# A change to a kernel

A Trainium2 kernel in raw Bass. Each change is traced through the code before it is run; then its result is given, and at the end why.

## The inputs

From the reference program:

~~~python
D_MODEL = 2048
BATCH = 1
SEQ = 512
DEPTH = 1
CHUNK = 64
HEAD_DIM = 128
SWA_Q_HEADS = 8
SWA_KV_HEADS = 2
SWA_GROUP = SWA_Q_HEADS // SWA_KV_HEADS
WINDOW = 128
WINDOW_CHUNKS = WINDOW // CHUNK
FOX_HEADS = 8
Q_BLOCK = 128
ROPE_THETA = 10000.0
D_FF = ((8 * D_MODEL // 3 + 255) // 256) * 256
EPS = 1e-6
NEG_INF = -1e30
SWA_Q_W = SWA_Q_HEADS * HEAD_DIM
SWA_KV_W = SWA_KV_HEADS * HEAD_DIM
FOX_W = FOX_HEADS * HEAD_DIM
IN_WIDTHS = (SWA_Q_W, SWA_KV_W, SWA_KV_W, FOX_W, FOX_W, FOX_W, FOX_HEADS, D_MODEL, D_MODEL)
IN_TOTAL = sum(IN_WIDTHS)
kernel_name = 'hybrid_swa_sink_fox_swiglu_adaln_block'
_drawn_inputs = setup_inputs
def setup_inputs(seed: int = 0) -> dict:
    key = jax.random.key(seed)
    ks = jax.random.split(key, 20)
    L, D = DEPTH, D_MODEL
    def nrm(k, shape, scale):
        return jax.random.normal(k, shape, jnp.float32) * scale
    return {
        'x': nrm(ks[0], (BATCH, SEQ, D), 1.0),
        'c': nrm(ks[1], (BATCH, D), 1.0),
        'w_ada': nrm(ks[2], (L, D, 6 * D), 0.5 * D ** -0.5),
        'b_ada': nrm(ks[3], (L, 6 * D), 0.01),
        'norm1_w': 1.0 + nrm(ks[4], (L, D), 0.02),
        'w_in': nrm(ks[5], (L, D, IN_TOTAL), D ** -0.5),
        'b_forget': 1.0 + nrm(ks[6], (L, FOX_HEADS), 0.5),
        'swa_q_norm_w': 1.0 + nrm(ks[7], (L, HEAD_DIM), 0.02),
        'swa_k_norm_w': 1.0 + nrm(ks[8], (L, HEAD_DIM), 0.02),
        'swa_sinks': nrm(ks[9], (L, SWA_Q_HEADS), 0.5),
        'fox_q_norm_w': 1.0 + nrm(ks[10], (L, HEAD_DIM), 0.02),
        'fox_k_norm_w': 1.0 + nrm(ks[11], (L, HEAD_DIM), 0.02),
        'w_o_swa': nrm(ks[12], (L, SWA_Q_W, D), SWA_Q_W ** -0.5),
        'w_o_fox': nrm(ks[13], (L, FOX_W, D), FOX_W ** -0.5),
        'w_out': nrm(ks[14], (L, D, D), D ** -0.5),
        'norm2_w': 1.0 + nrm(ks[15], (L, D), 0.02),
        'w_ffn_in': nrm(ks[16], (L, D, 2 * D_FF), D ** -0.5),
        'w_ffn_out': nrm(ks[17], (L, D_FF, D), D_FF ** -0.5),
    }
def setup_inputs(seed=0):
    import zlib
    import numpy as np
    out = dict(_drawn_inputs(seed))
    spreads = {}
    factors = {'b_ada': 5.848,
     'norm1_w': 8.0,
     'swa_q_norm_w': 8.0,
     'swa_k_norm_w': 8.0,
     'swa_sinks': 8.0,
     'fox_q_norm_w': 8.0,
     'fox_k_norm_w': 8.0,
     'norm2_w': 8.0}
    for name, (base, spread) in spreads.items():
        noise = np.random.default_rng([zlib.crc32(name.encode()), seed]).standard_normal(out[name].shape)
        drawn = base * np.exp(spread * noise) if base else spread * noise
        out[name] = __import__('jax').numpy.asarray(drawn.astype(out[name].dtype))
    for name, factor in factors.items():
        out[name] = (out[name] * factor).astype(out[name].dtype)
    return out
~~~

## The kernel

This version passes the check below. Parts that the changes do not touch are left out, as marked.

~~~python
from contextlib import ExitStack
import numpy as np
import concourse.bass as bass
from concourse import mybir
P = 128
ALU = mybir.AluOpType
ACT = mybir.ActivationFunctionType
F32 = mybir.dt.float32
F32R = mybir.dt.float32r
D = 2048
S = 512
TB = S // P
KD = D // P
DH = 128
HQ = 8
KVH = 2
GROUP = HQ // KVH
CHUNK = 64
DFF = ((8 * D // 3 + 255) // 256) * 256
EPS = 1e-6
NEG = -1e30
SCALE = DH ** -0.5
# ... lines 23 to 30 left out
IN_TOTAL = G0 + 2 * D
UK = 4
UN = 2 * P
RING = 4
LEAD = 3
GK = 2
G_N = KD // GK
F_R = G_N
A_R, A_N, A_I = F_R + KD // UK, 8, HQ
B_R, B_N, B_I = A_R + A_N * A_I, 8, HQ
C_R, C_N, C_I = B_R + B_N * B_I, 4, D // UN
D_R, D_N, D_I = C_R + C_N * C_I, 8, D // UN // 2
E_R, E_N, E_I = D_R + D_N * D_I, 24, DFF // (UK * P)
STEP = KD // UK
ADA0_STEPS = 2 * D // UN
ADA_A, ADA_C = ADA0_STEPS, ADA0_STEPS + 2 * A_I
ADA_D = ADA_C + C_I
F_U = STEP * ADA0_STEPS
A_U = F_U + KD // UK
B_U = A_U + 2 * A_N * A_I
C_U = B_U + B_N * B_I
D_U = C_U + 2 * C_N * C_I
E_U = D_U + 2 * D_N * D_I
CONST_W = P + 3 * S + 2 * P + HQ
# ... lines 55 to 67 left out
def build_block(nc, x, c, w_ada, b_ada, norm1_w, w_in, b_forget, swa_q_norm_w, swa_k_norm_w,
                swa_sinks, fox_q_norm_w, fox_k_norm_w, w_o_swa, w_o_fox, w_out, norm2_w,
                w_ffn_in, w_ffn_out, consts, out):
    with ExitStack() as ctx:
        def sem(name):
            return ctx.enter_context(nc.semaphore(name))
        T = 4 * S
        arena_base = (nc.sbuf_base + 31) // 32 * 32
        arena_bytes = nc.sbuf_usable_end - arena_base
        def at(name, offset, cols, dt=F32):
            assert offset + 4 * cols <= arena_bytes, (name, offset, cols)
            return nc.alloc_sbuf_tensor_at(name, [P, cols], dt, offset=arena_base + offset)
        H = 0
        STORE = H + 2 * KD * T
        RAW = STORE + 36 * T
        WHI = RAW + RING * 4 * UK * UN
        WLO = WHI + RING * 4 * UK * UN
        SMALL = WLO + RING * 4 * UK * UN
        FORGET = SMALL + 2560
        TAB = FORGET + 2 * T
        WORK = TAB + 2 * T
# ... lines 89 to 92 left out
        w_hi = at("w_hi", WHI, RING * UK * UN, F32R)
        w_lo = at("w_lo", WLO, RING * UK * UN, F32R)
# ... lines 95 to 97 left out
        g_raw = at("g_raw", STORE + 2 * TB * 4 * D, 2 * GK * 4 * P)
# ... lines 99 to 106 left out
        x2 = at("x2", STORE, KD * S)
# ... lines 108 to 127 left out
        ident, ones, mod, bada, vec = (small[n] for n in ("ident", "ones", "mod", "bada", "vec"))
        cact, a1, a2, wy, wx = (small[n] for n in ("cact", "a1", "a2", "wy", "wx"))
        sinks, sel, bf, eps, ss, rr = (small[n] for n in ("sinks", "sel", "bf", "eps", "ss", "rr"))
        colraw, rowmax, negmax, rowsum = (small[n] for n in ("colraw", "rowmax", "negmax", "rowsum"))
        esink, rinv, sinkcol = (small[n] for n in ("esink", "rinv", "sinkcol"))
        fq_rows = at("fq_rows", FORGET, S, F32R)
        fk_rows = at("fk_rows", FORGET + T, S, F32R)
# ... lines 135 to 148 left out
        BW = TAB + T + 8 * P
        logits = at("logits", BW, 10 * P)
        pt = at("pt", BW + 40 * P, 10 * P)
        o_rows = at("o_rows", BW + 40 * P, S)
        gst = at("gst", BW + 80 * P, 2 * S)
        q_fox = at("q_fox", BW + 40 * P, S)
        fq_head = at("fq_head", BW + 40 * P + T, S, F32R)
        q_swa = at("q_swa", BW + 80 * P + T, S)
        gates = at("gates", W4, 4 * S)
        fz = at("fz", STORE + 4 * T, 4 * S)
        bank = [ctx.enter_context(nc.psum_tensor(f"bank{b}", [P, S], F32)) for b in range(8)]
        x_fm = nc.dram_tensor("x_fm", [KD, P, S], F32).ap()
        gate_fm = nc.dram_tensor("gate_fm", [2 * KD, P, S], F32).ap()
        raw_landed = [sem(f"raw_landed{s}") for s in range(RING)]
        hi_done, lo_done, unit_done = sem("hi_done"), sem("lo_done"), sem("unit_done")
        ada_mac, ada_summed, ada_cols = sem("ada_mac"), sem("ada_summed"), sem("ada_cols")
# ... lines 165 to 172 left out
        x_turned, xt_copied, x_spilled, xn_ready = (
            sem("x_turned"), sem("xt_copied"), sem("x_spilled"), sem("xn_ready"))
        h_full, h_hi_done, h_ready = sem("h_full"), sem("h_hi_done"), sem("h_ready")
        act_evicted = sem("act_evicted")
        tab_landed, vec_zeroed, y_rooted, x_rooted = sem("tab_landed"), sem("vec_zeroed"), sem("y_rooted"), sem("x_rooted")
        sink_set, sumsq_zero, a1_step = sem("sink_set"), sem("sumsq_zero"), sem("a1_step")
        f_act, f_dve = sem("f_act"), sem("f_dve")
        y_posts, y_stats, y_chain = sem("y_posts"), sem("y_stats"), sem("y_chain")
        x_posts, x_stats, x_chain = sem("x_posts"), sem("x_stats"), sem("x_chain")
        masks_landed = sem("masks_landed")
        q_copied, fq_done = sem("q_copied"), sem("fq_done")
        s_done, s_stats, negmax_done, p_done, sums_added, rinv_done = (
            sem("s_done"), sem("s_stats"), sem("negmax_done"), sem("p_done"), sem("sums_added"), sem("rinv_done"))
# ... lines 186 to 193 left out
        g_act, u_mul, u_hi_done, u_ready = sem("g_act"), sem("u_mul"), sem("u_hi_done"), sem("u_ready")
        acc_done = sem("acc_done")
# ... lines 196 to 206 left out
        def tile(t, n, width=S):
            if isinstance(n, int):
                return t[:, n * width:(n + 1) * width]
            return t[:, bass.ds(n * width, width)]
        def col(t, n, k=1):
            return t[:, n:n + k] if isinstance(n, int) else t[:, bass.ds(n, k)]
        def unit(t, u):
            return t[:, (u % RING) * UK * UN:(u % RING + 1) * UK * UN]
# ... lines 215 to 220 left out
        after = {id(a): b for a, b in zip((ph_f, ph_a, ph_b, ph_c, ph_d),
                                          (ph_a, ph_b, ph_c, ph_d, ph_e))}
        def ahead(ph, i, j, last):
            j += LEAD
            if j < ph["n"]:
                return ph, i, j
            if not last:
                return ph, i + 1, j - ph["n"]
            if ph is ph_e:
                return None
            return after[id(ph)], 0, j - ph["n"]
        def numbers(ph, i, j):
            k = 2 if ph["ada"] is not None else 1
            u = ph["u"] + k * j
            return ph["r"] + ph["n"] * i + j, u % RING, u // RING + i * (k * ph["n"] // RING)
        def each(eng, n, body):
            if n > 1:
                with eng.Fori(0, n - 1) as i:
                    body(i, False)
            body(n - 1, True)
        fox_blocks = [list(range(qb + 1)) for qb in range(TB)]
        swa_blocks = [list(range(max(qb - 1, 0), qb + 1)) for qb in range(TB)]
        def starts(blocks):
            n, got = 0, []
            for b in blocks:
                got.append(n)
                n += len(b)
            return got
# ... lines 249 to 265 left out
            def load(u, src, width=UN):
                dst = unit(w_raw, u).rearrange("p (k n) -> p k n", k=UK)
                sp.dma_start(dst[:, :, 0:width], src).then_inc(raw_landed[u % RING], 32)
            def load_pair(u, kq, col0, col1):
                dst = unit(w_raw, u).rearrange("p (k n) -> p k n", k=UK)
                for t, c0 in enumerate((col0, col1)):
                    sp.dma_start(dst[:, :, t * P:(t + 1) * P],
                                 w_in_k[:, kq * UK:(kq + 1) * UK, bass.ds(c0, P)]).then_inc(raw_landed[u % RING], 16)
            def load_ada(u, kq, c0):
                load(u, w_ada_k[:, kq * UK:(kq + 1) * UK, bass.ds(c0, UN)])
            def split(r):
                sp.wait_ge(lo_done, r + 1)
            def summed(a):
                sp.wait_ge(ada_mac, UK * (a + 1))
# ... lines 280 to 286 left out
            def load_first(p, slot):
                k0 = p * GK
                rows = w_in_k[:, k0:k0 + GK, KA0:KA0 + 4 * P] if isinstance(p, int) else \
                    w_in_k[:, bass.ds(k0, GK), KA0:KA0 + 4 * P]
                sp.dma_start(g_raw[:, slot * GK * 4 * P:(slot + 1) * GK * 4 * P].rearrange("p (k n) -> p k n", k=GK),
                             rows).then_inc(g_landed[slot], 16)
# ... lines 293 to 363 left out
        def _(pe):
            def gemm(r, slot, hi, lo, k0, banks, first, last, ready=None, reads=None, ks=range(UK)):
                if ks[0] == 0:
                    pe.wait_ge(lo_done, r + 1)
                whi, wlo = unit(w_hi, slot), unit(w_lo, slot)
                for k in ks:
                    if ready is not None:
                        pe.wait_ge(ready, reads(k0 + k))
                    for t, b in enumerate(banks):
                        cols = slice(k * UN + t * P, k * UN + (t + 1) * P)
                        first_k, last_k = first and k == 0, last and k == UK - 1
                        xh, xl = tile(hi, k0 + k), tile(lo, k0 + k)
                        nc.tensor.matmul(bank[b][:], lhsT=whi[:, cols], rhs=xh, start=first_k, stop=False)
                        nc.tensor.matmul(bank[b][:], lhsT=whi[:, cols], rhs=xl, start=False, stop=False)
                        mm = nc.tensor.matmul(bank[b][:], lhsT=wlo[:, cols], rhs=xh, start=False, stop=last_k)
                if ks[-1] == UK - 1:
                    mm.then_inc(unit_done, 1)
            def cols_of_step(s):
                pe.wait_ge(ada_summed, s + 3)
                pe.wait_ge(col_copied, s + 1)
                for t in range(2):
                    mm = nc.tensor.matmul(bank[4][:, t:t + 1], lhsT=ada_sum[:, t * P:(t + 1) * P],
                                          rhs=ones[:, 0:1], start=True, stop=True)
                mm.then_inc(ada_cols, 1)
# ... lines 388 to 425 left out
            def y_post(y, evicted):
                pe.wait_ge(act_evicted, evicted)
                pe.wait_ge(y_stats, y + 1)
                nc.tensor.matmul(bank[6][:], lhsT=ones[:], rhs=tile(sq, 0), start=True, stop=True)
                for tb in range(TB):
                    mm = nc.tensor.transpose(bank[7][:, tb * P:(tb + 1) * P],
                                             sq[:, S + tb * P:S + (tb + 1) * P], ident[:])
                mm.then_inc(y_posts, 1)
# ... lines 434 to 460 left out
            def probabilities(blocks, where, n):
                pe.wait_ge(p_done, n)
                for b in range(sum(len(x) for x in blocks)):
                    bk, cb = where[b]
                    mm = nc.tensor.transpose(bank[bk][:, cb * P:(cb + 1) * P], logits[:, b * P:(b + 1) * P], ident[:])
                mm.then_inc(p_turned, 1)
            def weighted_values(blocks, v0, n):
                pe.wait_ge(pt_act, n)
                pe.wait_ge(pt_dve, n)
                for qb, b0 in enumerate(starts(blocks)):
                    for m, kb in enumerate(blocks[qb]):
                        v = val[:, bass.ds(v0 + kb * P, P)]
                        mm = nc.tensor.matmul(bank[4][:, qb * P:(qb + 1) * P],
                                              lhsT=pt[:, (b0 + m) * P:(b0 + m + 1) * P], rhs=v,
                                              start=m == 0, stop=m == len(blocks[qb]) - 1)
                mm.then_inc(pv_done, 1)
            def turn_output(n):
                pe.wait_ge(o_scaled, n)
                for qb in range(TB):
                    mm = nc.tensor.transpose(bank[5][:, qb * P:(qb + 1) * P], o_rows[:, qb * P:(qb + 1) * P], ident[:])
                mm.then_inc(o_turned, 1)
            pe.wait_ge(y_stats, KVH + HQ + 1)
            pe.wait_ge(col_copied, ADA_C + 1)
            with pe.Fori(0, B_I) as h:
                for j in range(B_N):
# ... lines 486 to 521 left out
                    if j == 7:
                        pe.wait_ge(o_ready, 2 * h + 3)
                        turn_output(2 * h + 2)
            pe.wait_ge(act_evicted, 34)
            with pe.Fori(0, C_I) as i:
                pe.wait_ge(o_ready, 2 * HQ + 2)
                for j in range(C_N):
                    if j == 0:
                        pe.wait_ge(m_step, 6 * i + 2)
                    if j == 2:
                        pe.wait_ge(act_evicted, 35)
                        pe.wait_ge(m_step, 6 * i + 4)
                    hi, lo = ((oa_hi, oa_lo), (of_hi, of_lo))[j // 2]
# ... lines 535 to 545 left out
                         m_ready if j < 4 else None, lambda k: k + 3)
                    if j in (2, 6):
                        cols_of_step(ADA_D + 2 * i + j // 4)
            pe.wait_ge(x2_summed, KD + 2)
            pe.wait_ge(col_copied, ADA_D + 2 * D_I + 1)
            nc.tensor.matmul(bank[4][:], lhsT=ones[:], rhs=sumsq[:], start=True, stop=True).then_inc(r2_sum, 1)
            with pe.Fori(0, E_I) as i:
                waits = [(acc_done, 7, 8), (acc_done, 8, 8), (act_evicted, 36, 2), (u_mul, 2, 4),
                         (act_evicted, 37, 2), (u_mul, 4, 4)] + [(acc_done, 9 + n, 8) for n in range(6)]
                def banks_free(q):
                    s0, n0, step0 = waits[q]
                    pe.wait_ge(s0, i * step0 + n0)
                    return ((2, 3), (0, 1))[q % 2]
                for q in range(4):
                    banks = banks_free(q)
                    for j in range(4 * q, 4 * q + 4):
                        gemm(E_R + E_N * i + j, E_R + j, h_hi, h_lo, UK * (j % 4), banks, j % 4 == 0,
                             j % 4 == 3, h_ready if q == 0 else None, lambda k: KD + k + 3)
                for ks in ((0, 1), (2, 3)):
                    for q in (4, 5):
                        j = 12 + q
                        banks = banks_free(q) if ks[0] == 0 else ((2, 3), (0, 1))[q % 2]
                        gemm(E_R + E_N * i + j, E_R + j, u_hi, u_lo, 0, banks, True, True, u_ready,
                             lambda k: i * UK + k + 1, ks)
                for q in range(6, 12):
                    j = 12 + q
                    gemm(E_R + E_N * i + j, E_R + j, u_hi, u_lo, 0, banks_free(q), True, True)
            for m in range(TB * TB):
                n4, tb = m // TB, m % TB
                if tb == 0:
                    pe.wait_ge(acc_done, 8 * E_I + (2 * n4 + 2 if n4 == 0 else 8))
                if m >= 8:
                    pe.wait_ge((out_copied_a, out_copied_d)[m % 2], (m - 8) // 2 + 1)
                for q in range(TB):
                    f0 = (n4 * TB + q) * S + tb * P
                    mm = nc.tensor.transpose(bank[(m + 4) % 8][:, q * P:(q + 1) * P], x2[:, f0:f0 + P], ident[:])
                mm.then_inc(o_block_turned, 1)
        @block.scalar
        def _(act):
            def split(ph, i, j, last):
                at_ = ahead(ph, i, j, last)
                if at_ is None:
                    return
                r, slot, use = numbers(*at_)
                act.wait_ge(raw_landed[slot], use * 32 + 32)
                if not isinstance(r, int) or r >= RING:
                    act.wait_ge(unit_done, r - RING + 1)
                ws = numbers(at_[0], 0, at_[2])[0] % RING
                n = P if at_[0] is ph_f else UN
                view = [unit(t, s).rearrange("p (k n) -> p k n", k=UK)[:, :, 0:n]
                        for t, s in ((w_raw, slot), (w_hi, ws))]
                nc.scalar.activation(view[1], view[0], ACT.Copy).then_inc(hi_done, 1)
            def copy_cols(s):
                act.wait_ge(ada_cols, s + 2)
                act.wait_ge(mod_ready, s + 1)
                nc.scalar.activation(colraw[:], bank[4][:, 0:2], ACT.Copy).then_inc(col_copied, 1)
# ... lines 602 to 621 left out
            def h_tile(n, k, t, src, a, b, whole):
                act.wait_ge(h_ready, n + 1)
                nc.scalar.activation(tile(whole, t), src, ACT.Identity, scale=a, bias=b).then_inc(h_full, 1)
                act.wait_ge(h_full, n + 1)
                nc.scalar.activation(tile(h_hi, k), tile(whole, t), ACT.Copy).then_inc(h_hi_done, 1)
            with act.Fori(0, G_N // 4) as i:
                for q in range(4):
                    p = 4 * i + q
                    act.wait_ge(g_landed[q % 2], 32 * i + 16 * (q // 2) + 16)
                    nc.scalar.activation(unit(w_hi, q), g_raw[:, (q % 2) * UK * UN:(q % 2 + 1) * UK * UN],
                                         ACT.Copy).then_inc(hi_done, 1)
                    copy_cols(2 * p)
                    copy_cols(2 * p + 1)
# ... lines 635 to 639 left out
            def y_evict(y, b):
                nc.scalar.activation(tile(sq, 0), bank[b][:], ACT.Square)
                nc.scalar.activation(tile(rot, y), bank[b][:], ACT.Copy)
                nc.scalar.activation(tile(sq, 1), bank[b + 1][:], ACT.Copy).then_inc(act_evicted, 1)
            def y_roots(y):
                act.wait_ge(y_posts, y + 1)
                nc.scalar.activation(tile(rs, 0), bank[6][:], ACT.Sqrt, bias=eps[:], scale=1.0 / DH).then_inc(y_rooted, 1)
                nc.scalar.activation(tile(val, y), bank[7][:], ACT.Copy).then_inc(y_stats, 1)
            for j in range(LEAD):
                split(ph_f, 0, j - LEAD, False)
            act.wait_ge(unit_done, G_N)
            y_evict(0, 2)
            for j in range(4):
                split(ph_f, 0, j, True)
                if j == 1:
                    y_roots(0)
                    y_evict(1, 0)
            act.wait_ge(unit_done, F_R + 4)
            act.wait_ge(tab_landed, 16 * 5)
            nc.scalar.activation(fz[0:HQ, 0:S], bank[5][0:HQ, :], ACT.Identity, bias=bf[0:HQ, :]).then_inc(act_evicted, 1)
            def forget():
                act.wait_ge(f_dve, 1)
                nc.scalar.activation(fz[0:HQ, 2 * S:3 * S], fz[0:HQ, S:2 * S], ACT.Exp).then_inc(f_act, 1)
                act.wait_ge(f_act, 1)
                nc.scalar.activation(fz[0:HQ, 3 * S:4 * S], fz[0:HQ, 2 * S:3 * S], ACT.Ln,
                                     bias=ones[0:HQ, 0:1]).then_inc(f_act, 1)
            forget()
            def heads(i, last):
                for j in range(A_N):
                    split(ph_a, i, j, last)
                    if j == 1:
                        act.wait_ge(x_chain, 4 * i + 4)
                        act.wait_ge(y_chain, 6 * i + 6)
                        y_roots(i + 1)
                    if j == 3:
                        copy_cols(ADA_A + 2 * i)
                    if j == 4:
                        act.wait_ge(unit_done, A_R + A_N * i + 4)
                        nc.scalar.activation(tile(sq, 0), bank[2][:], ACT.Square)
                        nc.scalar.activation(tile(sq, 1), bank[3][:], ACT.Square)
                        nc.scalar.activation(tile(qf, i), bank[2][:], ACT.Copy)
                        nc.scalar.activation(tile(kf, i), bank[3][:], ACT.Copy).then_inc(act_evicted, 1)
                    if j == 5:
                        act.wait_ge(x_posts, i + 1)
                        act.wait_ge(y_chain, 6 * i + 12)
                        for t in range(2):
                            nc.scalar.activation(tile(rs, t), bank[4 + t][:], ACT.Sqrt, bias=eps[:],
                                                 scale=1.0 / DH).then_inc(x_stats if t else x_rooted, 1)
                    if j == 7:
                        copy_cols(ADA_A + 2 * i + 1)
                act.wait_ge(unit_done, A_R + A_N * i + 8)
                y_evict(i + KVH, 0)
            each(act, A_I, heads)
            act.wait_ge(x_chain, 4 * A_I + 4)
            act.wait_ge(y_chain, 6 * (KVH + HQ - 1))
            y_roots(KVH + HQ - 1)
            def exponentials(blocks, n, h=None):
                act.wait_ge(negmax_done, n)
                for qb, b0 in enumerate(starts(blocks)):
                    w = slice(b0 * P, (b0 + len(blocks[qb])) * P)
                    ex = nc.scalar.activation(logits[:, w], logits[:, w], ACT.Exp, bias=negmax[:, qb:qb + 1],
                                              accum_out=rowsum[:, qb:qb + 1])
                if h is not None:
                    ex = nc.scalar.activation(esink[:], negmax[:], ACT.Exp, bias=sinkcol[:])
                ex.then_inc(p_done, 1)
            def gate(b, n):
                for t in range(2):
                    g = nc.scalar.activation(tile(gst, t), bank[b + t][:], ACT.Sigmoid)
                g.then_inc(act_evicted, 1)
            def head_pair(h, last):
                for j in range(B_N):
# ... lines 711 to 733 left out
            def merge(i, last):
                for j in range(C_N):
                    split(ph_c, i, j, last)
                    if j == 2:
                        copy_cols(ADA_C + i)
                act.wait_ge(m_step, 6 * i + 12)
                for t in range(2):
                    nc.scalar.activation(tile(h_hi, 2 * i + t), tile(gates, t), ACT.Copy).then_inc(m_hi_done, 1)
            each(act, C_I, merge)
            def project(i, last):
                for j in range(D_N):
                    split(ph_d, i, j, last)
                    if j in (3, 7):
                        copy_cols(ADA_D + 2 * i + j // 4)
                    if j == 4:
                        squares(2 * i)
                squares(2 * i + 1)
            def squares(d):
                act.wait_ge(x2_done, 2 * d + 6)
                act.wait_ge(x2_summed, 2 * d + 2)
                for t in range(2):
                    nc.scalar.activation(tile(sq2, t), tile(x2, 2 * d + t), ACT.Square).then_inc(x2_squared, 1)
# ... lines 756 to 786 left out
        def _(dve):
            v = nc.vector
            def split(ph, i, j, last):
                at_ = ahead(ph, i, j, last)
                if at_ is None:
                    return
                r, slot, use = numbers(*at_)
                dve.wait_ge(hi_done, r + 1)
                ws = numbers(at_[0], 0, at_[2])[0] % RING
                n = P if at_[0] is ph_f else UN
                raw, hi, lo = [unit(t, s).rearrange("p (k n) -> p k n", k=UK)[:, :, 0:n]
                               for t, s in ((w_raw, slot), (w_hi, ws), (w_lo, ws))]
                v.tensor_tensor(lo, raw, hi.bitcast(F32), ALU.subtract).then_inc(lo_done, 1)
                p, ii, jj = at_
                if p["ada"] is not None:
                    acc = ada_acc if p is ph_a else ada_acc2
                    mac(p["ada"] + p["n"] // STEP * ii + jj // STEP, jj % STEP, p["u"] + 2 * jj + 1,
                        ii * (2 * p["n"] // RING), acc, jj // STEP % 2, p is not ph_a)
            def mac(s, kq, u, uses, accs, s_set, strict):
                dve.wait_ge(raw_landed[u % RING], (u // RING + uses) * 32 + 32)
                w = unit(w_raw, u)
                for k in range(UK):
                    acc = accs[:, (2 * s_set + k % 2) * UN:(2 * s_set + k % 2 + 1) * UN]
                    wk, ck = w[:, k * UN:(k + 1) * UN], cact[:, kq * UK + k:kq * UK + k + 1]
                    if kq == 0 and k < 2:
                        if k == 0:
                            dve.wait_ge(ada_summed, s + (2 if strict else 1))
                        v.tensor_scalar(acc, wk, ck, None, ALU.mult).then_inc(ada_mac, 1)
                    else:
                        dve.wait_ge(ada_mac, s * STEP * UK + kq * UK + k - 1)
                        v.scalar_tensor_tensor(out=acc, in0=wk, scalar=ck, in1=acc, op0=ALU.mult,
                                               op1=ALU.add).then_inc(ada_mac, 1)
            v.memset(vecrows[:], 0.0).then_inc(vec_zeroed, 1)
            v.memset(eps[:], EPS)
            v.memset(ones[:], 1.0).then_inc(ones_set, 1)
            dve.wait_ge(vecs_turned, 1)
            v.tensor_copy(vec[:], bank[5][:, 0:64]).then_inc(vecs_copied, 1)
            v.tensor_copy(bada[:], bank[5][:, P:P + 6 * KD]).then_inc(vecs_copied, 1)
            dve.wait_ge(vecs_copied, 2)
            n0 = 3 * KD
            v.tensor_scalar(wy[:, 0:KVH], ones[:, 0:KVH], vec[:, n0 + 1:n0 + 2], None, ALU.mult)
            v.tensor_scalar(wy[:, KVH:KVH + HQ], ones[:, 0:HQ], vec[:, n0:n0 + 1], SCALE, ALU.mult, ALU.mult)
# ... lines 829 to 833 left out
            for tb in range(TB):
                v.tensor_scalar(diag[:, tb * P:(tb + 1) * P], ident[:], rr[:, tb:tb + 1], None,
                                ALU.mult).then_inc(diag_ready, 1)
            dve.wait_ge(cact_done, 1)
            with dve.Fori(0, G_N // 4) as i:
                for q in range(4):
                    p = 4 * i + q
                    for j in range(2 * STEP):
                        mac(2 * p + j // STEP, j % STEP, j, 2 * p, ada_acc, j // STEP, False)
                        if j == STEP - 1:
                            dve.wait_ge(hi_done, p + 1)
                            v.tensor_tensor(unit(w_lo, q), g_raw[:, (q % 2) * UK * UN:(q % 2 + 1) * UK * UN],
                                            unit(w_hi, q).bitcast(F32), ALU.subtract).then_inc(lo_done, 1)
            for j in range(LEAD):
                split(ph_f, 0, j - LEAD, False)
            def y_norm(y):
                hd, r0, tmp = tile(rot, y), tile(rs, 0), tile(rs, 1)
                n = 6 * y
                half = DH // 2
                dve.wait_ge(y_rooted, y + 1)
                v.reciprocal(r0, r0).then_inc(y_chain, 1)
                dve.wait_ge(y_chain, n + 1)
                v.scalar_tensor_tensor(out=hd, in0=hd, scalar=col(wy, y), in1=r0, op0=ALU.mult,
                                       op1=ALU.mult).then_inc(y_chain, 1)
                dve.wait_ge(y_chain, n + 2)
                v.tensor_tensor(tmp[0:half], hd[half:DH], sin[half:DH, :], ALU.mult).then_inc(y_chain, 1)
                v.tensor_tensor(tmp[half:DH], hd[0:half], sin[0:half, :], ALU.mult).then_inc(y_chain, 1)
                dve.wait_ge(y_chain, n + 4)
                v.tensor_tensor(hd, hd, cos[:], ALU.mult).then_inc(y_chain, 1)
                dve.wait_ge(y_chain, n + 5)
                v.tensor_tensor(hd, hd, tmp, ALU.add).then_inc(y_chain, 1)
            for j in range(4):
                split(ph_f, 0, j, True)
                if j == 2:
                    dve.wait_ge(tab_landed, 16 * 5)
                    y_norm(0)
            f = [fz[0:HQ, n * S:(n + 1) * S] for n in range(4)]
            dve.wait_ge(act_evicted, 3)
            v.scalar_tensor_tensor(out=f[1], in0=f[0], scalar=-1.0, in1=f[0], op0=ALU.mult,
                                   op1=ALU.min).then_inc(f_dve, 1)
            dve.wait_ge(f_act, 2)
            v.scalar_tensor_tensor(out=f[2], in0=f[0], scalar=0.0, in1=f[3], op0=ALU.min,
                                   op1=ALU.subtract).then_inc(f_dve, 1)
            dve.wait_ge(f_dve, 2)
            v.memset(f[0], 1.0).then_inc(f_dve, 1)
            dve.wait_ge(f_dve, 3)
            v.tensor_tensor_scan(f[1], f[0], f[2], 0.0, ALU.mult, ALU.add).then_inc(f_dve, 1)
            v.memset(fq_rows[:].bitcast(F32), 0.0)
            v.memset(fk_rows[:].bitcast(F32), 0.0).then_inc(f_dve, 1)
            dve.wait_ge(f_dve, 5)
            for r0 in (64, 96):
                v.memset(fq_rows[r0:r0 + HQ, :].bitcast(F32), 1.0)
            for r0 in (0, 32):
                v.memset(fk_rows[r0:r0 + HQ, :].bitcast(F32), 1.0)
            v.tensor_copy(fq_rows[0:HQ, :], f[1]).then_inc(f_dve, 1)
            dve.wait_ge(f_dve, 6)
            v.tensor_tensor(f[2], f[1], fq_rows[0:HQ, :].bitcast(F32), ALU.subtract).then_inc(f_dve, 1)
            dve.wait_ge(f_dve, 7)
            v.tensor_copy(fq_rows[32:32 + HQ, :], f[2])
            v.tensor_scalar(fk_rows[64:64 + HQ, :], fq_rows[0:HQ, :].bitcast(F32), -1.0, None, ALU.mult)
            v.tensor_scalar(fk_rows[96:96 + HQ, :], f[2], -1.0, None, ALU.mult).then_inc(f_dve, 1)
            def heads(i, last):
                for j in range(A_N):
                    split(ph_a, i, j, last)
                    if j == 1:
                        y_norm(i + 1)
                    if j == 5:
                        for t, hd in enumerate((qf, kf)):
                            dve.wait_ge((x_rooted, x_stats)[t], i + 1)
                            v.reciprocal(tile(rs, t), tile(rs, t)).then_inc(x_chain, 1)
                        for t, hd in enumerate((qf, kf)):
                            dve.wait_ge(x_chain, 4 * i + 4 + t + 1)
                            v.scalar_tensor_tensor(out=tile(hd, i), in0=tile(hd, i), scalar=wx[:, t:t + 1],
                                                   in1=tile(rs, t), op0=ALU.mult, op1=ALU.mult).then_inc(x_chain, 1)
            each(dve, A_I, heads)
            y_norm(KVH + HQ - 1)
            def masked(blocks, where, mask, n, stats, h=None):
                if h is not None:
                    dve.wait_ge(sink_set, h + 1)
# ... lines 913 to 922 left out
                if h is None:
                    v.tensor_scalar(negmax[:], rowmax[:], -1.0, None, ALU.mult).then_inc(negmax_done, 1)
                else:
                    v.tensor_scalar(negmax[:], rowmax[:], sinkcol[:], -1.0, ALU.max, ALU.mult).then_inc(negmax_done, 1)
            def scale_output(n):
                dve.wait_ge(pv_done, n)
                dve.wait_ge(rinv_done, n)
                v.tensor_tensor(o_rows[:].rearrange("p (q d) -> p q d", q=TB),
                                bank[4][:].rearrange("p (q d) -> p q d", q=TB),
                                rinv[:].rearrange("p (q a) -> p q a", a=1).to_broadcast([P, TB, P]),
                                ALU.mult).then_inc(o_scaled, 1)
            def low_output(dst, hi, n):
                dve.wait_ge(o_hi_done, n)
                v.tensor_tensor(dst, bank[5][:], hi.bitcast(F32), ALU.subtract).then_inc(o_ready, 1)
# ... lines 937 to 968 left out
                def gated(t4, b):
                    v.tensor_tensor(tile(gates, t4), bank[b][:], tile(gates, t4), ALU.mult).then_inc(m_step, 1)
# ... lines 971 to 988 left out
            def residual(i, q):
                d = 2 * i + q
                dve.wait_ge(unit_done, D_R + D_N * i + 4 * q + 4)
                dve.wait_ge(xr_landed[q], 16 * i + 16)
                for t in range(2):
                    v.scalar_tensor_tensor(out=tile(x2, 2 * d + t), in0=bank[(2, 0)[q] + t][:],
                                           scalar=col(mod, 2 * KD + 2 * d + t), in1=tile(xr, 2 * q + t),
                                           op0=ALU.mult, op1=ALU.add).then_inc(x2_done, 1)
            def project(i, last):
                for j in range(D_N):
                    split(ph_d, i, j, last)
                    if j == 4:
                        residual(i, 0)
                residual(i, 1)
# ... lines 1003 to 1010 left out
            for k in range(KD):
                if k >= 2:
                    dve.wait_ge(h_full, KD + k - 1)
                v.tensor_tensor(tile(h2_t, k % 2), tile(x2, k), r2[:], ALU.mult).then_inc(h2_scaled, 1)
            def ffn(i, last):
                for j in range(E_N):
                    split(ph_e, i, j, last)
                    if j in (8, 16):
                        dve.wait_ge(unit_done, E_R + E_N * i + j)
                        dve.wait_ge(act_evicted, 2 * i + 36 + (j - 8) // 8)
                        for t in range(2):
                            v.tensor_tensor(tile(u_full, t), bank[t][:], tile(sg, t), ALU.mult).then_inc(u_mul, 1)
                        for t in range(2):
                            n = (j - 8) // 4 + t
                            dve.wait_ge(u_hi_done, 4 * i + n + 1)
                            v.tensor_tensor(tile(u_lo, n), tile(u_full, t), tile(u_hi, n).bitcast(F32),
                                            ALU.subtract).then_inc(u_ready, 1)
                    if j > 16:
                        accumulate(i, j - 17)
                accumulate(i, 7)
            def accumulate(i, q):
                dve.wait_ge(unit_done, E_R + E_N * i + 17 + q)
                for t in range(2):
                    n = 2 * q + t
                    ins = v.scalar_tensor_tensor(out=tile(x2, n), in0=bank[(2, 0)[q % 2] + t][:],
                                                 scalar=mod[:, 5 * KD + n:5 * KD + n + 1], in1=tile(x2, n),
                                                 op0=ALU.mult, op1=ALU.add)
                ins.then_inc(acc_done, 1)
            each(dve, E_I, ffn)
            for m in range(TB * TB):
                if m % 2 == 1:
# ... lines 1042 to 1046 left out
        def _(pool):
# ... lines 1048 to 1057 left out
            def step(s, accs, s_set, ct):
                pool.wait_ge(ada_mac, s * (STEP * UK) + STEP * UK)
                pool.wait_ge(ada_cols, s + 1)
                even, odd = (accs[:, (2 * s_set + n) * UN:(2 * s_set + n + 1) * UN] for n in range(2))
                g.tensor_tensor(ada_sum[:], even, odd, ALU.add).then_inc(ada_summed, 1)
                pool.wait_ge(col_copied, s + 2)
                g.tensor_tensor(col(mod, ct, 2), colraw[:], col(bada, ct, 2), ALU.add).then_inc(mod_ready, 1)
            pool.wait_ge(x_spilled, 16 * 4)
            pool.wait_ge(r_copied, 1)
            def low(k, t, kk, fl):
                pool.wait_ge(h_hi_done, k + 1)
                g.tensor_tensor(tile(h_lo, kk), tile(fl, t), tile(h_hi, kk).bitcast(F32),
                                ALU.subtract).then_inc(h_ready, 1)
            with pool.Fori(0, G_N) as i:
                for t in range(2):
                    g.tensor_tensor(tile(xn, 2 * i + t), tile(xn, 2 * i + t), rbc[:], ALU.mult).then_inc(xn_ready, 1)
                step(2 * i, ada_acc, 0, 2 * i + KD)
                pool.wait_ge(mod_ready, 2 * i + 2)
                g.tensor_tensor(col(a1, 2 * i, 2), col(mod, 2 * i + KD, 2), ones[:, 0:2], ALU.add).then_inc(a1_step, 1)
                pool.wait_ge(a1_step, i + 1)
                g.tensor_tensor(col(a1, 2 * i, 2), col(a1, 2 * i, 2), col(vec, 2 * i + KD, 2),
                                ALU.mult).then_inc(scale_ready, 1)
                step(2 * i + 1, ada_acc, 1, 2 * i)
                for t in range(2):
                    low(2 * i + t, t, 2 * i + t, full)
            with pool.Fori(0, A_I) as i:
                for q in range(2):
                    step(ADA_A + 2 * i + q, ada_acc, q, 2 * ADA_A + 4 * i + 2 * q)
            pool.wait_ge(y_chain, 6 * (KVH + HQ))
            pool.wait_ge(x_chain, 4 * HQ + 4)
            c0 = P + 2 * S
            pool.dma_start(foxmask[:], consts[:, c0:c0 + S]).then_inc(masks_landed, 16)
# ... lines 1090 to 1092 left out
            def spills(h, last):
                for q in range(2):
                    pool.wait_ge(act_evicted, 2 * h + 20 + q)
                    pool.dma_start(gate_fm[bass.ds(2 * h + q * KD, 2)].rearrange("k p s -> p k s"),
                                   gst[:].rearrange("p (k s) -> p k s", k=2)).then_inc(gate_spilled, 16)
                if not last:
                    pool.wait_ge(o_turned, 2 * h + 4)
                    g.tensor_copy(q_fox[:], tile(qf, h + 1)).then_inc(q_copied, 1)
                    pool.wait_ge(gate_spilled, 32 * h + 32)
                    g.tensor_copy(q_swa[:], tile(rot, h + 1 + KVH)).then_inc(q_copied, 1)
# ... lines 1103 to 1114 left out
            def add_squares(d):
                for t in range(2):
                    pool.wait_ge(x2_squared, 2 * d + t + 1)
                    pool.wait_ge(x2_summed, 2 * d + t + 2)
                    g.tensor_tensor(sumsq[:], sumsq[:], tile(sq2, t), ALU.add).then_inc(x2_summed, 1)
# ... lines 1120 to 1130 left out
_INS = ["x", "c", "w_ada", "b_ada", "norm1_w", "w_in", "b_forget", "swa_q_norm_w", "swa_k_norm_w",
        "swa_sinks", "fox_q_norm_w", "fox_k_norm_w", "w_o_swa", "w_o_fox", "w_out", "norm2_w",
        "w_ffn_in", "w_ffn_out"]
def kernel(**inputs):
# ... lines 1135 to 1138 left out
    for name in _INS:
        a = np.ascontiguousarray(inputs[name])
        arrays[f"in_{name}"] = a
        args.append(nc.dram_tensor(f"in_{name}", a.shape, mybir.dt.from_np(a.dtype), kind="ExternalInput").ap())
    table = shape_constants()
    arrays["in_consts"] = table
    args.append(nc.dram_tensor("in_consts", table.shape, F32, kind="ExternalInput").ap())
    args.append(nc.dram_tensor("out", (1, S, D), F32, kind="ExternalOutput").ap())
# ... lines 1147 to 1150 left out
~~~

## The check

Each version is built for the chip and then run in the instruction-level simulator with its race detector on. The run must end, and the outputs must be finite and agree with the reference within bounds. A version can fail by a data race, a semaphore race, a deadlock, NaN or inf, wrong values, a read of memory that it has not written, or a refusal by the build. The simulator fills memory that was never written with NaN and refuses most reads of bytes that still belong to an earlier tile.

## Change 1, to the kernel above

~~~diff
--- before.py
+++ after.py
@@ -155,7 +155,7 @@
         fq_head = at("fq_head", BW + 40 * P + T, S, F32R)
         q_swa = at("q_swa", BW + 80 * P + T, S)
         gates = at("gates", W4, 4 * S)
-        fz = at("fz", STORE + 4 * T, 4 * S)
+        fz = at("fz", FORGET, 2 * S)
         bank = [ctx.enter_context(nc.psum_tensor(f"bank{b}", [P, S], F32)) for b in range(8)]
         x_fm = nc.dram_tensor("x_fm", [KD, P, S], F32).ap()
         gate_fm = nc.dram_tensor("gate_fm", [2 * KD, P, S], F32).ap()
@@ -549,13 +549,16 @@
             pe.wait_ge(x2_summed, KD + 2)
             pe.wait_ge(col_copied, ADA_D + 2 * D_I + 1)
             nc.tensor.matmul(bank[4][:], lhsT=ones[:], rhs=sumsq[:], start=True, stop=True).then_inc(r2_sum, 1)
+            def ffn_banks(q):
+                return (((2, 3), (0, 1))[q % 2] if q < 4 else ((4, 5), (6, 7), (2, 3), (0, 1))[q % 4])
             with pe.Fori(0, E_I) as i:
                 waits = [(acc_done, 7, 8), (acc_done, 8, 8), (act_evicted, 36, 2), (u_mul, 2, 4),
-                         (act_evicted, 37, 2), (u_mul, 4, 4)] + [(acc_done, 9 + n, 8) for n in range(6)]
+                         (acc_done, 5, 8), (acc_done, 6, 8), (act_evicted, 37, 2), (u_mul, 4, 4)] + [
+                         (acc_done, 9 + n, 8) for n in range(4)]
                 def banks_free(q):
                     s0, n0, step0 = waits[q]
                     pe.wait_ge(s0, i * step0 + n0)
-                    return ((2, 3), (0, 1))[q % 2]
+                    return ffn_banks(q)
                 for q in range(4):
                     banks = banks_free(q)
                     for j in range(4 * q, 4 * q + 4):
@@ -564,7 +567,7 @@
                 for ks in ((0, 1), (2, 3)):
                     for q in (4, 5):
                         j = 12 + q
-                        banks = banks_free(q) if ks[0] == 0 else ((2, 3), (0, 1))[q % 2]
+                        banks = banks_free(q) if ks[0] == 0 else ffn_banks(q)
                         gemm(E_R + E_N * i + j, E_R + j, u_hi, u_lo, 0, banks, True, True, u_ready,
                              lambda k: i * UK + k + 1, ks)
                 for q in range(6, 12):
@@ -573,7 +576,7 @@
             for m in range(TB * TB):
                 n4, tb = m // TB, m % TB
                 if tb == 0:
-                    pe.wait_ge(acc_done, 8 * E_I + (2 * n4 + 2 if n4 == 0 else 8))
+                    pe.wait_ge(acc_done, 8 * E_I + (6 if n4 == 0 else 8))
                 if m >= 8:
                     pe.wait_ge((out_copied_a, out_copied_d)[m % 2], (m - 8) // 2 + 1)
                 for q in range(TB):
@@ -656,14 +659,12 @@
                     y_evict(1, 0)
             act.wait_ge(unit_done, F_R + 4)
             act.wait_ge(tab_landed, 16 * 5)
-            nc.scalar.activation(fz[0:HQ, 0:S], bank[5][0:HQ, :], ACT.Identity, bias=bf[0:HQ, :]).then_inc(act_evicted, 1)
+            act.wait_ge(f_dve, 1)
+            nc.scalar.activation(fz[0:HQ, S:2 * S], bank[5][0:HQ, :], ACT.Identity, bias=bf[0:HQ, :]).then_inc(act_evicted, 1)
             def forget():
-                act.wait_ge(f_dve, 1)
-                nc.scalar.activation(fz[0:HQ, 2 * S:3 * S], fz[0:HQ, S:2 * S], ACT.Exp).then_inc(f_act, 1)
-                act.wait_ge(f_act, 1)
-                nc.scalar.activation(fz[0:HQ, 3 * S:4 * S], fz[0:HQ, 2 * S:3 * S], ACT.Ln,
-                                     bias=ones[0:HQ, 0:1]).then_inc(f_act, 1)
-            forget()
+                for n, (f, b) in enumerate(((ACT.Exp, 0.0), (ACT.Ln, ones[0:HQ, 0:1]))):
+                    act.wait_ge((f_dve, f_act)[n], 2 - n)
+                    nc.scalar.activation(fz[0:HQ, 0:S], fz[0:HQ, 0:S], f, bias=b).then_inc(f_act, 1)
             def heads(i, last):
                 for j in range(A_N):
                     split(ph_a, i, j, last)
@@ -685,6 +686,8 @@
                         for t in range(2):
                             nc.scalar.activation(tile(rs, t), bank[4 + t][:], ACT.Sqrt, bias=eps[:],
                                                  scale=1.0 / DH).then_inc(x_stats if t else x_rooted, 1)
+                    if j == 3 and last:
+                        forget()
                     if j == 7:
                         copy_cols(ADA_A + 2 * i + 1)
                 act.wait_ge(unit_done, A_R + A_N * i + 8)
@@ -819,6 +822,11 @@
             v.memset(vecrows[:], 0.0).then_inc(vec_zeroed, 1)
             v.memset(eps[:], EPS)
             v.memset(ones[:], 1.0).then_inc(ones_set, 1)
+            v.memset(fq_rows[:].bitcast(F32), 0.0)
+            for r0 in (64, 96):
+                v.memset(fq_rows[r0:r0 + HQ, :].bitcast(F32), 1.0)
+            v.memset(fk_rows[:].bitcast(F32), 0.0)
+            v.memset(fk_rows[32:32 + HQ, :].bitcast(F32), 1.0).then_inc(f_dve, 1)
             dve.wait_ge(vecs_turned, 1)
             v.tensor_copy(vec[:], bank[5][:, 0:64]).then_inc(vecs_copied, 1)
             v.tensor_copy(bada[:], bank[5][:, P:P + 6 * KD]).then_inc(vecs_copied, 1)
@@ -840,10 +848,6 @@
                     p = 4 * i + q
                     for j in range(2 * STEP):
                         mac(2 * p + j // STEP, j % STEP, j, 2 * p, ada_acc, j // STEP, False)
-                        if j == STEP - 1:
-                            dve.wait_ge(hi_done, p + 1)
-                            v.tensor_tensor(unit(w_lo, q), g_raw[:, (q % 2) * UK * UN:(q % 2 + 1) * UK * UN],
-                                            unit(w_hi, q).bitcast(F32), ALU.subtract).then_inc(lo_done, 1)
             for j in range(LEAD):
                 split(ph_f, 0, j - LEAD, False)
             def y_norm(y):
@@ -867,36 +871,35 @@
                 if j == 2:
                     dve.wait_ge(tab_landed, 16 * 5)
                     y_norm(0)
-            f = [fz[0:HQ, n * S:(n + 1) * S] for n in range(4)]
-            dve.wait_ge(act_evicted, 3)
-            v.scalar_tensor_tensor(out=f[1], in0=f[0], scalar=-1.0, in1=f[0], op0=ALU.mult,
-                                   op1=ALU.min).then_inc(f_dve, 1)
-            dve.wait_ge(f_act, 2)
-            v.scalar_tensor_tensor(out=f[2], in0=f[0], scalar=0.0, in1=f[3], op0=ALU.min,
-                                   op1=ALU.subtract).then_inc(f_dve, 1)
-            dve.wait_ge(f_dve, 2)
-            v.memset(f[0], 1.0).then_inc(f_dve, 1)
-            dve.wait_ge(f_dve, 3)
-            v.tensor_tensor_scan(f[1], f[0], f[2], 0.0, ALU.mult, ALU.add).then_inc(f_dve, 1)
-            v.memset(fq_rows[:].bitcast(F32), 0.0)
-            v.memset(fk_rows[:].bitcast(F32), 0.0).then_inc(f_dve, 1)
-            dve.wait_ge(f_dve, 5)
-            for r0 in (64, 96):
-                v.memset(fq_rows[r0:r0 + HQ, :].bitcast(F32), 1.0)
-            for r0 in (0, 32):
-                v.memset(fk_rows[r0:r0 + HQ, :].bitcast(F32), 1.0)
-            v.tensor_copy(fq_rows[0:HQ, :], f[1]).then_inc(f_dve, 1)
-            dve.wait_ge(f_dve, 6)
-            v.tensor_tensor(f[2], f[1], fq_rows[0:HQ, :].bitcast(F32), ALU.subtract).then_inc(f_dve, 1)
-            dve.wait_ge(f_dve, 7)
-            v.tensor_copy(fq_rows[32:32 + HQ, :], f[2])
-            v.tensor_scalar(fk_rows[64:64 + HQ, :], fq_rows[0:HQ, :].bitcast(F32), -1.0, None, ALU.mult)
-            v.tensor_scalar(fk_rows[96:96 + HQ, :], f[2], -1.0, None, ALU.mult).then_inc(f_dve, 1)
+            f0, z = fz[0:HQ, 0:S], fz[0:HQ, S:2 * S]
+            def forget():
+                dve.wait_ge(f_act, 2)
+                v.scalar_tensor_tensor(out=z, in0=z, scalar=0.0, in1=f0, op0=ALU.min,
+                                       op1=ALU.subtract).then_inc(f_dve, 1)
+                dve.wait_ge(f_dve, 3)
+                v.tensor_tensor_scan(f0, z, z, 0.0, ALU.add, ALU.min).then_inc(f_dve, 1)
+                dve.wait_ge(f_dve, 4)
+                v.tensor_copy(fk_rows[0:HQ, :], f0).then_inc(f_dve, 1)
+                dve.wait_ge(f_dve, 5)
+                hi = fk_rows[0:HQ, :].bitcast(F32)
+                v.tensor_tensor(fq_rows[32:32 + HQ, :], f0, hi, ALU.subtract)
+                v.tensor_scalar(fk_rows[64:64 + HQ, :], hi, -1.0, None, ALU.mult).then_inc(f_dve, 1)
+                dve.wait_ge(f_dve, 6)
+                v.tensor_scalar(fk_rows[96:96 + HQ, :], fq_rows[32:32 + HQ, :].bitcast(F32), -1.0, None, ALU.mult)
+                v.tensor_copy(fq_rows[0:HQ, :], hi).then_inc(f_dve, 1)
+                dve.wait_ge(f_dve, 7)
+                v.memset(fk_rows[0:HQ, :].bitcast(F32), 1.0).then_inc(f_dve, 1)
             def heads(i, last):
                 for j in range(A_N):
                     split(ph_a, i, j, last)
                     if j == 1:
                         y_norm(i + 1)
+                    if j == 2 and last:
+                        dve.wait_ge(act_evicted, 3)
+                        v.scalar_tensor_tensor(out=f0, in0=z, scalar=-1.0, in1=z, op0=ALU.mult,
+                                               op1=ALU.min).then_inc(f_dve, 1)
+                    if j == 4 and last:
+                        forget()
                     if j == 5:
                         for t, hd in enumerate((qf, kf)):
                             dve.wait_ge((x_rooted, x_stats)[t], i + 1)
@@ -1032,7 +1035,7 @@
                 dve.wait_ge(unit_done, E_R + E_N * i + 17 + q)
                 for t in range(2):
                     n = 2 * q + t
-                    ins = v.scalar_tensor_tensor(out=tile(x2, n), in0=bank[(2, 0)[q % 2] + t][:],
+                    ins = v.scalar_tensor_tensor(out=tile(x2, n), in0=bank[(4, 6, 2, 0)[q % 4] + t][:],
                                                  scalar=mod[:, 5 * KD + n:5 * KD + n + 1], in1=tile(x2, n),
                                                  op0=ALU.mult, op1=ALU.add)
                 ins.then_inc(acc_done, 1)
@@ -1068,9 +1071,12 @@
                 pool.wait_ge(h_hi_done, k + 1)
                 g.tensor_tensor(tile(h_lo, kk), tile(fl, t), tile(h_hi, kk).bitcast(F32),
                                 ALU.subtract).then_inc(h_ready, 1)
-            with pool.Fori(0, G_N) as i:
+            def pair(i, q):
                 for t in range(2):
                     g.tensor_tensor(tile(xn, 2 * i + t), tile(xn, 2 * i + t), rbc[:], ALU.mult).then_inc(xn_ready, 1)
+                pool.wait_ge(hi_done, i + 1)
+                g.tensor_tensor(unit(w_lo, q), g_raw[:, (q % 2) * UK * UN:(q % 2 + 1) * UK * UN],
+                                unit(w_hi, q).bitcast(F32), ALU.subtract).then_inc(lo_done, 1)
                 step(2 * i, ada_acc, 0, 2 * i + KD)
                 pool.wait_ge(mod_ready, 2 * i + 2)
                 g.tensor_tensor(col(a1, 2 * i, 2), col(mod, 2 * i + KD, 2), ones[:, 0:2], ALU.add).then_inc(a1_step, 1)
@@ -1080,6 +1086,9 @@
                 step(2 * i + 1, ada_acc, 1, 2 * i)
                 for t in range(2):
                     low(2 * i + t, t, 2 * i + t, full)
+            with pool.Fori(0, G_N // 4) as i4:
+                for q in range(4):
+                    pair(4 * i4 + q, q)
             with pool.Fori(0, A_I) as i:
                 for q in range(2):
                     step(ADA_A + 2 * i + q, ada_acc, q, 2 * ADA_A + 4 * i + 2 * q)
~~~

### Trace

1. Hunks in order.
- `fz` moves to `FORGET`, 2·S columns, over `fq_rows` and `fk_rows`.
- PE gets `ffn_banks`, a new `waits` list, and a final wait of `8 * E_I + 6`.
- ACT writes the forget logits to `fz[0:HQ, S:2*S]` after `f_dve` 1. Its Exp and Ln run in place, at j == 3 of the last head.
- DVE memsets the forget rows at the start, loses the first-phase `w_lo` subtraction, and runs a new `forget()` in the last head.
- `accumulate` uses banks (4, 6, 2, 0).
- Pool's loop becomes 2 trips of 4 `pair` calls, and `pair` takes over the `w_lo` subtraction with its `lo_done` increment.

2. Bytes of `fz`. T = 2048, so `fz[:, 0:S]` is exactly `fq_rows` and `fz[:, S:2S]` exactly `fk_rows`. Hence f0 = `fq_rows[0:8]` and z = `fk_rows[0:8]`. Whether an unprinted buffer also uses FORGET early cannot be seen in the left-out allocation lines.

3. `f_dve` counts. Start memsets 1, -|z| 2, log-sigmoid 3, scan 4, hi copy 5, low and -hi 6, -low and the hi copy into fq 7, last memset 8. The old total was also 8, so an unseen wait on 8 keeps its meaning. ACT waits 1 before writing z, then `(f_dve, f_act)[n], 2 - n` gives `f_dve` 2 for Exp and `f_act` 1 for Ln. DVE waits `f_act` 2. The numbers agree.

4. Values. f0 = min(-z, z) = -|z|; Exp, then Ln with bias 1, gives ln(1+e^-|z|); z becomes min(z, 0) minus that. The scan computes min(state + z, z). With state ≤ 0 and z ≤ 0 the sum never exceeds z, so this is the cumulative sum; the first trip gives min(0+z, z) = z. hi goes to `fk_rows[0:8]` after wait 4, when the scan has read z. low goes to `fq_rows[32:40]`, -hi to fk 64, -low to fk 96, hi to fq 0 after wait 6 (f0 was read before that increment), and ones to fk 0 after wait 7. Rows 64 and 96 of fq and 32 of fk hold ones from the start. The final layout equals the old one. The two-input operation reads f0 and hi, both starting in quadrant 0.

5. Can the last head deadlock? DVE issues f0 at j == 2 after `act_evicted` 3, reached before the heads. ACT's forget at j == 3 needs only `f_dve` 2. DVE's forget at j == 4 follows its split(4), which needs ACT's split(4), which follows ACT's forget. No cycle appears.

6. Do readers of the forget rows still come later? PE waits `y_stats` 11 before phase B. ACT's last `y_roots` follows `x_chain` 36, which DVE reaches at j == 5 of the last head, after `forget()`. That closes it independently of unseen waits.

7. Start memsets: `v.memset(fq_rows, 0.0)` is followed without a wait by memsets of rows 64 and 96, and the same holds for fk and row 32. Is this an unordered write after write? The old code had `f_dve` 5 between them. Start quadrants run 0, 64, 96, 0, 32, so each differs from the previous output's. The Trainium skill's VectorE page says such an instruction is held until every earlier Vector instruction has finished. On the chip the writes are ordered. Whether the detector credits this is not shown, so a residue of risk remains. The later ACT write of z and the DVE write of f0 are ordered through `f_dve` 1.

8. `w_lo` on Pool. At pair p it waits `hi_done` p+1, exactly what DVE waited. ACT's hi for pair p follows `copy_cols(2p-1)`, so the old lo also depended on that column step. Pool has left step 2p-1 by then: that step waits `col_copied` 2p+1, which this same copy supplies. p = 0 needs only `g_landed`; p = 7 needs `copy_cols(13)`. No new cycle. Slots q = 0..3 match `unit(w_hi, q)`. All operands are SBUF, legal for Pool.

9. `lo_done` now has two incrementers, Pool for 1..8 and DVE from 9. Can DVE's first increment pass Pool's eighth? DVE's phase F split waits `hi_done` 9. ACT issues that after `copy_cols(15)`, which waits `mod_ready` 16. From `pool.wait_ge(mod_ready, 2 * i + 2)` after step 2i, the baseline is 1, so 16 is step 14's increment, in pair 7 and behind Pool's eighth `lo_done`. The skill gives each Q7 strict FIFO and completion only when all eight cores signal, so the increments are ordered.

10. Removed DVE wait on `hi_done`: does DVE overrun an accumulator? `mac(s)` still waits `ada_summed` s+1, and step s sets s+3, so s = 2 needs step 0's sum and s = 15 step 13's. Sets alternate by two; covered.

11. FFN banks: q 0..11 use 2, 0, 2, 0, 4, 6, 2, 0, 4, 6, 2, 0 (pair bases). `accumulate` 0..7 uses 4, 6, 2, 0, 4, 6, 2, 0: equal. The old waits imply an `acc_done` baseline of 8.
- Trip i: q0 needs previous q'=6, 8i+7; q1 8i+8; q2 the first eviction, 36+2i; q3 `u_mul` 4i+2.
- q4 needs previous q'=4, 8+8(i-1)+5 = 8i+5; q5 8i+6.
- q6 needs the second eviction, 37+2i; q7 `u_mul` 4i+4.
- q8..q11 need 8i+9..8i+12.
All match, and the list has 4+4+4 = 12 entries.

12. First trip, i = 0: bank 4 held the sum of squares. q0's gemm waits `h_ready` KD+3, which descends from DVE multiplying by `r2`, itself derived from bank 4, so that read is finished. Banks 5 to 7 were read in earlier phases, before those DVE and ACT operations. Last trip: transposes start in banks 4..7; their last readers are q'=4 and 5, count 8(E_I-1)+8+6 = 8·E_I+6, the new constant. Banks 0..3 wait 8·E_I+8. x2 tiles 0..3 are finished at +2.

13. Weighing: bank rotation, counters and forget arithmetic close. The riskiest access is the overlapping start memsets without a semaphore, closed on the chip by the changed start quadrant; a data race report is the main alternative, followed by an unseen alias at FORGET. The forecast is a pass with moderate confidence.

Verdict before the run: it passes the check (chance of passing: 66 in 100).

### Result

The version failed with a data race.

~~~text
RaceCondition: Single-core race (core 0)
WRITE(fq_rows_79) without proper synchronization with prior op WRITE(fq_rows_79) which is DVE instruction #4, but this WRITE is only synchronized with DVE instructions through #0.
Prior Instruction I-4756 : DVE Memset out=[dt.float32@fq_rows_79_set:[[512, 128], [1, 512]]] mode=Const constant=0 
Current Instruction I-4757 : DVE Memset out=[dt.float32@fq_rows_79_set+32768:[[512, 8], [1, 512]]] mode=Const constant=1065353216 
~~~

## Trying a fix

Step 7: I-4756 is the zero memset of `fq_rows`, DVE #4; I-4757 sets eight rows at +32768, row 64, to ones, with DVE synchronized only through #0. `fk_rows` row 32 repeats the slip. A completion wait is needed; `ones_set` supplies one without renumbering `f_dve`.

~~~diff
--- before.py
+++ after.py
@@ -822,9 +822,10 @@
             v.memset(vecrows[:], 0.0).then_inc(vec_zeroed, 1)
             v.memset(eps[:], EPS)
+            v.memset(fq_rows[:].bitcast(F32), 0.0)
+            v.memset(fk_rows[:].bitcast(F32), 0.0)
             v.memset(ones[:], 1.0).then_inc(ones_set, 1)
-            v.memset(fq_rows[:].bitcast(F32), 0.0)
+            dve.wait_ge(ones_set, 1)
             for r0 in (64, 96):
                 v.memset(fq_rows[r0:r0 + HQ, :].bitcast(F32), 1.0)
-            v.memset(fk_rows[:].bitcast(F32), 0.0)
             v.memset(fk_rows[32:32 + HQ, :].bitcast(F32), 1.0).then_inc(f_dve, 1)
             dve.wait_ge(vecs_turned, 1)
~~~

Both zero memsets now precede the `ones` memset in DVE order, and its completion is waited for before any row is set to 1.0. `f_dve` still counts 1 to 8. The patch assumes that no left-out line increments `ones_set`, which is likely. The larger risk is a fault hidden so far: an unprinted early user of FORGET, or the two incrementers of `lo_done`. A pass is more likely than not. Chance of passing: 77 in 100.

The patched version passed the check.

The run confirms that the wait on `ones_set` ends the reported race and that no other fault hid behind it in the check; the patched version was not run on a chip. The patch puts a completion wait between the zeroing and the ones of both tiles, which is the order that the detector missed. No run tested the `fk_rows` half alone. The forecast's one-incrementer reading of `ones_set` rests on left-out lines, as it says. What is given up: `ones_set` now rises after two full zero memsets. An increment of a separate semaphore on the second zero memset, with a wait on it before the ones, would also serve.

## Why change 1 failed

The message reports two overlapping DVE writes with no completion wait between them: this detector does not take DVE's program order as enough. In the passing kernel the zeroing ended with `then_inc(f_dve, 1)`, and `dve.wait_ge(f_dve, 5)` stood before the ones. Change 1 moved the memsets and dropped that wait.

On a chip, the Trainium skill's VectorE held-instruction model starts an instruction only after all earlier Vector instructions finish when its output quadrant differs from the last output's. Start partitions run 0, 64, 96, 0, 32, so each overlapping pair is held. By that model only the checker objects. The page calls it a model without a vendor document, so message and page disagree about whether the pair is ordered. Not run on a chip.

The trace in hindsight. Step 7 found the exact pair, and named the lost `f_dve` 5 wait, but closed it with "On the chip the writes are ordered", while admitting "Whether the detector credits this is not shown". The check was a simulator with a race detector, so a hold on the chip could not close the question. Step 13 then ranked the race as an alternative instead of the forecast.

The printed code pointed the other way. The old block kept a same-engine semaphore between the zeroing and the ones memsets of both tiles, though the ones began at partition 64 there too, and `y_norm` waits on `y_chain` between its dependent DVE instructions. Step 7 also writes "Start quadrants run 0, 64, 96, 0, 32"; those are start partitions, and the quadrants are 0, 2, 3, 0, 1.

The recounts of `f_dve`, `lo_done`, `ada_summed` and the `acc_done` waits in steps 3, 9, 10 and 11 hold.

To carry over. When a change moves DVE instructions that touch the same bytes and at least one of them writes, such as a full-tensor memset and the partial memsets over it, check that a completion wait or an explicit drain still stands between them. A hold from differing start quadrants may order the chip, but this detector did not accept it in place of a semaphore.
